# A change to a kernel

A Trainium2 kernel in Tile for eight cores. Each change is traced through the code before it is run; then its result is given, and at the end why.

## The inputs

From the reference program:

~~~python
D_MODEL = 2048
BATCH = 1
SEQ = 256
DEPTH = 1
D_MIX = D_MODEL
D_FOX = D_MIX // 2
D_HGRN = D_MIX - D_FOX
FOX_HEADS = 8
FOX_HEAD_DIM = D_FOX // FOX_HEADS
HGRN_EXPAND = 128
HGRN_HEADS = D_HGRN // HGRN_EXPAND
HGRN_DV = D_HGRN // HGRN_HEADS
D_FF = 5632
CONV_WIDTH = 3
PLE_DIM = 256
Q_BLOCK = 128
CHUNK = 64
EPS = 1e-6
OFF_FOX_K = D_FOX
OFF_FOX_V = 2 * D_FOX
OFF_FOX_F = 3 * D_FOX
OFF_HG_Q = OFF_FOX_F + FOX_HEADS
OFF_HG_F = OFF_HG_Q + D_HGRN
OFF_HG_I = OFF_HG_F + D_HGRN
OFF_HG_G = OFF_HG_I + D_HGRN
N_IN = OFF_HG_G + D_HGRN
kernel_name = 'fox_hgrn2_parallel_hybrid_block'
_drawn_inputs = setup_float32
def setup_float32(seed: int = 0) -> dict:
    key = jax.random.key(0)
    ks = jax.random.split(key, 20)
    f32 = jnp.float32
    def nrm(k, shape, fan_in):
        return jax.random.normal(k, shape, f32) * fan_in ** -0.5
    def gain(k, shape):
        return 1.0 + 0.01 * jax.random.normal(k, shape, f32)
    return {
        'x': jax.random.normal(ks[0], (BATCH, SEQ, D_MODEL), f32),
        'p': jax.random.normal(ks[1], (DEPTH, BATCH, SEQ, PLE_DIM), f32),
        'g_mix_pre': gain(ks[2], (DEPTH, D_MODEL)),
        'w_in': nrm(ks[3], (DEPTH, D_MODEL, N_IN), D_MODEL),
        'b_fox_f': jax.random.uniform(ks[4], (DEPTH, FOX_HEADS), f32, minval=1.0, maxval=4.0),
        'w_hgrn_lb': 0.1 * jax.random.normal(ks[5], (DEPTH, D_HGRN), f32),
        'g_hgrn_out': gain(ks[6], (DEPTH, HGRN_DV)),
        'w_out': nrm(ks[7], (DEPTH, D_MIX, D_MODEL), D_MIX),
        'g_mix_post': gain(ks[8], (DEPTH, D_MODEL)),
        'g_ffn_pre': gain(ks[9], (DEPTH, D_MODEL)),
        'w_up': nrm(ks[10], (DEPTH, D_MODEL, 2 * D_FF), D_MODEL),
        'conv_w': nrm(ks[11], (DEPTH, CONV_WIDTH, 2 * D_FF), CONV_WIDTH),
        'conv_b': 0.01 * jax.random.normal(ks[12], (DEPTH, 2 * D_FF), f32),
        'w_down': nrm(ks[13], (DEPTH, D_FF, D_MODEL), D_FF),
        'g_ffn_post': gain(ks[14], (DEPTH, D_MODEL)),
        'g_ple_in': gain(ks[15], (DEPTH, D_MODEL)),
        'w_ple_gate': nrm(ks[16], (DEPTH, D_MODEL, D_MODEL), D_MODEL),
        'w_ple_proj': nrm(ks[17], (DEPTH, PLE_DIM, D_MODEL), PLE_DIM),
        'g_ple_post': gain(ks[18], (DEPTH, D_MODEL)),
    }
def setup_float32(seed=0):
    import zlib
    import numpy as np
    out = dict(_drawn_inputs(seed))
    spreads = {}
    factors = {'g_mix_pre': 3.495,
     'g_hgrn_out': 34.377,
     'g_mix_post': 35.768,
     'g_ffn_pre': 40.4,
     'conv_b': 41.867,
     'g_ffn_post': 184.293,
     'g_ple_in': 175.018,
     'g_ple_post': 200.0}
    for name, (base, spread) in spreads.items():
        noise = np.random.default_rng([zlib.crc32(name.encode()), seed]).standard_normal(out[name].shape)
        drawn = base * np.exp(spread * noise) if base else spread * noise
        out[name] = __import__('jax').numpy.asarray(drawn.astype(out[name].dtype))
    for name, factor in factors.items():
        out[name] = (out[name] * factor).astype(out[name].dtype)
    return out
def setup_inputs():
    return {k: jnp.asarray(v).astype(jnp.bfloat16) for k, v in setup_float32(0).items()}
~~~

## The kernel

This version passes the check below.

~~~python
import numpy as np
import concourse.bass as bass
from concourse import mybir
ACTF = mybir.ActivationFunctionType
ALU = mybir.AluOpType
AX = mybir.AxisListType
BF = mybir.dt.bfloat16
HF = mybir.dt.float16
F32 = mybir.dt.float32
EPS = 1e-6
D = 2048
G8 = [list(range(8))]
HS = (64, 32, 16, 8, 4, 2, 1)
def input_shard_spec():
    a = ("core_a", "core_b", "hbm")
    return {
        "w_out": (None, None, a),
        "w_down": (None, a, None),
        "w_ple_gate": (None, None, a),
        "w_ple_proj": (None, None, a),
        "g_mix_post": (None, a),
        "g_ffn_pre": (None, a),
        "g_ffn_post": (None, a),
        "g_ple_in": (None, a),
        "g_ple_post": (None, a),
    }
def _constants():
    t = np.arange(128)
    s = t[:, None]
    cols = [s > t]
    for h in HS:
        mid = t - t % (2 * h) + h - 1
        lower = (t % (2 * h)) < h
        cols.append(np.where(lower, (s > t) & (s <= mid), (s > mid) & (s <= t)))
    cols.append(s <= t)
    cols.append(s < t)
    s32, t32 = np.arange(128)[:, None] % 32, np.arange(32)[None, :]
    for h in HS[2:]:
        same = (s32 // (2 * h)) == (t32 // (2 * h))
        cols.append(same & (s32 % (2 * h) < h) & (t32 % (2 * h) >= h))
    cols.append(s32 == t32)
    return np.concatenate(cols, axis=1).astype(np.uint8)
def kernel(tc, ins, outs):
    nc = tc.nc
    pid = nc.sync.partition_id()
    E = mybir.EngineType
    with (
        tc.sbuf_pool(name="sb", bufs=1) as sb,
        tc.sbuf_pool(name="wk", bufs=2) as wk,
        tc.psum_pool(name="ps", bufs=1) as pp,
        tc.manual_schedule(engines={E.PE, E.Activation, E.DVE, E.Pool, E.SP}),
    ):
        _body(tc, nc, ins, outs, pid, sb, wk, pp)
def _body(tc, nc, ins, outs, pid, sb, wk, pp):
    act, vec, pool, pe, sp = nc.scalar, nc.vector, nc.gpsimd, nc.tensor, nc.sync
    share = {"fs00": "w_hf", "fs01": "w_hf2", "fs10": "w_hq", "fs11": "w_hq2", "fr00": "w_q", "fr01": "w_q2",
             "fr10": "w_k", "fr11": "w_k2", "HP0": "Yh", "HP1": "w_if", "OT0": "w_o", "OT1": "hT0", "w_mx": "hT1",
             "w_g": "x", "aT0": "EB", "aT1": "EK", "eh": "w_hg", "ja0": "EB", "jv0": "EK", "ja1": "EQ", "jv1": "prod"}
    def S(name, shape, dt=BF):
        return sb.tile(shape, dt, name=name, tag=share.get(name, name))
    def W(name, shape, dt=BF):
        return wk.tile(shape, dt, name=name)
    def P(bank, name, shape, dt=F32):
        return pp.tile(shape, dt, name=name, tag=f"b{bank}")
    def mm(out, lhsT, rhs, start, stop):
        return pe.matmul(out, lhsT, rhs, start=start, stop=stop, skip_group_check=True)
    def after(inst, other):
        tc.add_manual_dep(inst.ins, other.ins.name,
                          mybir.DependencyInfo(mybir.DependencyClass.Sync, mybir.DependencyReason.DATA),
                          reason="placed by hand")
    epst = S("epst", [128, 1], F32)
    vec.memset(epst[:], EPS)
    def rsqrt(out, ssum, n):
        act.activation(out, ssum, ACTF.Ln, scale=1.0 / n, bias=epst[:])
        act.activation(out, out, ACTF.Exp, scale=-0.5)
    x = S("x", [128, 2, D])
    xsrc = ins["x"][0].rearrange("(a p) f -> p a f", p=128)
    act.dma_start(out=x[:, 0, :], in_=xsrc[:, 0, :])
    act.dma_start(out=x[:, 1, :], in_=xsrc[:, 1, :])
    act.preload_act_table_set("natural_log_exp_and_others")
    gv = S("gv", [21, 128])
    sp.dma_start(out=gv[0:16, :], in_=ins["g_mix_pre"][0].rearrange("(k f) -> k f", f=128))
    const = nc.inline_tensor(_constants(), name="mix_consts")
    cu8 = S("cu8", list(const.shape), mybir.dt.uint8)
    win = ins["w_in"][0].rearrange("(kt p) n -> p kt n", p=128)
    def load_in(name, off):
        t = [S(name, [128, 8, 128]), S(name + "2", [128, 8, 128])]
        for c in range(2):
            sp.dma_start(out=t[c][:], in_=win[:, 8 * c : 8 * c + 8, bass.ds(pid * 128 + off, 128)])
        return [t[k // 8][:, k % 8, :] for k in range(16)]
    w_hf = load_in("w_hf", 4104)
    sp.dma_start(out=cu8[:], in_=const[:, :])
    for i, n in enumerate(("g_ffn_pre", "g_ple_in")):
        sp.dma_start(out=gv[16 + 2 * i : 18 + 2 * i, :], in_=ins[n][0].rearrange("(k f) -> k f", f=128))
    sp.dma_start(out=gv[20:21, :], in_=ins["g_hgrn_out"][0:1, :])
    w_hq = load_in("w_hq", 3080)
    w_if = S("w_if", [128, 16, 129])
    sp.dma_start(out=w_if[:, :, 0:128], in_=win[:, :, bass.ds(pid * 128 + 5128, 128)])
    sp.dma_start(out=w_if[:, :, 128:129], in_=win[:, :, bass.ds(pid + 3072, 1)])
    bfox = S("bfox", [128, 1])
    sp.dma_start(out=bfox[:], in_=ins["b_fox_f"][0:1, bass.ds(pid, 1)].to_broadcast([128, 1]))
    w_q = load_in("w_q", 0)
    w_k = load_in("w_k", 1024)
    w_hg = load_in("w_hg", 6152)
    w_v = load_in("w_v", 2048)
    w_o = S("w_o", [128, 16, 256])
    sp.dma_start(out=w_o[:], in_=ins["w_out"][0].rearrange("(kt p) n -> p kt n", p=128))
    ident = S("ident", [128, 128])
    pool.memset(ident[:], 1.0)
    pool.affine_select(ident[:], ident[:], pattern=[[1, 128]], base=0, channel_multiplier=-1,
                       compare_op=ALU.is_equal, fill=0.0)
    identh = S("identh", [128, 128], HF)
    pool.tensor_copy(identh[:], ident[:])
    c_one = S("c_one", [128, 128])
    pool.memset(c_one[:], 1.0)
    onef = S("onef", [128, 128], F32)
    pool.memset(onef[:], 1.0)
    AT = S("AT", [128, 2, 128], HF)
    pool.memset(AT[:], 0.0)
    Yh = S("Yh", [128, 8, 256], HF)
    Yf = S("Yf", [128, 8, 256], HF)
    STm = [S(f"STm{b}", [128, 8, 3], F32) for b in range(2)]
    H = [S(f"H{b}", [128, 8, 256], HF) for b in range(2)]
    fs = [[S(f"fs{b}{p}", [128, 8, 128]) for p in range(2)] for b in range(2)]
    def gather(cc, sem, dst, src):
        inc = cc.remote_dma_broadcast_einops(dst, src, remote_sem=sem, repeat="R p f -> S p R f")
        cc.wait_inc(sem, inc, acquire=[dst])
    with tc.collective(replica_groups=G8, shared_outs=[Yh[:], Yf[:], STm[0][:], STm[1][:], H[0][:], H[1][:]],
                       sems=6) as cc:
        ss = S("ss", [128, 2, 2], F32)
        s0 = S("s0", [128, 2], F32)
        rx = S("rx", [128, 2], F32)
        pg = P(6, "pg", [128, 16], BF)
        pe.transpose(pg[:], gv[0:16, :], ident[0:16, 0:16])
        gT = S("gT", [128, 16], F32)
        for a in range(2):
            ja = S(f"ja{a}", [128, 1024])
            jv = S(f"jv{a}", [128, 1024])
            act.activation(ja[:], x[:, a, 0:1024], ACTF.Square, accum_out=ss[:, a, 0:1])
            vec.scalar_tensor_tensor(jv[:], x[:, a, 1024:2048], 1.0, x[:, a, 1024:2048], ALU.mult, ALU.mult,
                                     accum_out=ss[:, a, 1:2])
            if a == 0:
                vec.tensor_copy(gT[:], pg[:])
        hT0 = S("hT0", [128, 8, 256], HF)
        hT1 = S("hT1", [128, 8, 256], HF)
        hT = [(hT0, hT1)[k // 8][:, k % 8, :] for k in range(16)]
        ptx = [P(g, f"ptx{g}", [128, 4, 256], BF) for g in range(4)]
        for a in range(2):
            for kt in range(16):
                pe.transpose(ptx[kt // 4][:, kt % 4, 128 * a : 128 * a + 128], x[:, a, 128 * kt : 128 * kt + 128], ident[:])
        def evac(g):
            t = (hT0, hT1)[g // 2]
            k0 = 4 * (g % 2)
            if g % 2 == 0:
                vec.tensor_tensor(t[:, k0 : k0 + 4, :], ptx[g][:],
                                  gT[:, 4 * g : 4 * g + 4].unsqueeze(2).to_broadcast([128, 4, 256]), ALU.mult)
            else:
                for k in range(4):
                    act.activation(t[:, k0 + k, :], ptx[g][:, k, :], ACTF.Copy, scale=gT[:, 4 * g + k : 4 * g + k + 1])
        evac(0)
        evac(1)
        vec.tensor_tensor(s0[:], ss[:, :, 0], ss[:, :, 1], ALU.add)
        evac(2)
        evac(3)
        rsqrt(rx[:], s0[:], D)
        diag = S("diag", [128, 2, 128], F32)
        for a in range(2):
            pool.tensor_scalar(diag[:, a, :], ident[:], rx[:, a : a + 1], None, ALU.mult)
        cst = S("cst", [128, 1152])
        pool.tensor_copy(cst[:], cu8[:, 0:1152])
        c_seg = cst[:, 0:1024]
        c_pre = cst[:, 1024:1152]
        c_msk = S("c_msk", [128, 192])
        pool.tensor_copy(c_msk[:], cu8[:, 1280:1472])
        c_cau = S("c_cau", [128, 128])
        pool.tensor_scalar(c_cau[:], cu8[:, 1152:1280], -1e30, None, ALU.mult)
        bfx = S("bfx", [128, 1], F32)
        pool.tensor_copy(bfx[:], bfox[:])
        def tokmajor(bank, name, w, n):
            ps = P(bank, name, [128, 2, n])
            for kt in range(16):
                for b in range(2):
                    mm(ps[:, b, :], hT[kt][:, 128 * b : 128 * b + 128], w[kt], b == 0 and kt == 0, kt == 15)
            return ps
        def featmajor(bank, name, w):
            ps = P(bank, name, [128, 256])
            for kt in range(16):
                mm(ps[:], w[kt], hT[kt], kt == 0, kt == 15)
            return ps
        pz = tokmajor(4, "pz_hf", w_hf, 128)
        prB = P(6, "prB", [128, 2, 128])
        for a in range(2):
            mm(prB[:, a, :], onef[:], diag[:, a, :], True, True)
        rB = S("rB", [128, 256], F32)
        zt = S("zt", [128, 2, 128], F32)
        ab = S("ab", [128, 2, 128], F32)
        zm = S("zm", [128, 2, 128], F32)
        lf = S("lf", [128, 2, 128], HF)
        kk = S("kk", [128, 2, 128], HF)
        for b in range(2):
            vec.tensor_scalar(zt[:, b], pz[:, b], rx[:, b : b + 1], None, ALU.mult)
        act.activation(ab[:], zt[:], ACTF.Abs)
        act.activation(ab[:], ab[:], ACTF.Exp, scale=-1.0)
        act.activation(ab[:], ab[:], ACTF.Ln, bias=1.0)
        vec.tensor_scalar(zm[:], zt[:], 0.0, -1.0, ALU.max, ALU.mult)
        vec.tensor_copy(rB[:], prB[:].rearrange("p a t -> p (a t)"))
        vec.scalar_tensor_tensor(lf[:], zt[:], 0.0, ab[:], ALU.min, ALU.subtract)
        vec.tensor_tensor(zm[:], zm[:], ab[:], ALU.subtract)
        act.activation(kk[:], zm[:], ACTF.Exp)
        ps_hq = featmajor(7, "ps_hq", w_hq)
        qT = S("qT", [128, 2, 128], HF)
        vec.tensor_tensor(qT[:].rearrange("p b t -> p (b t)"), ps_hq[:], rB[:], ALU.mult)
        EB = S("EB", [128, 2, 8, 128], HF)
        for b in range(2):
            for c in range(2):
                pD = P(2 * b + c, f"pD{b}{c}", [128, 512])
                if b == 1 and c == 0:
                    mm(pD[:, 0:128], lf[:, b, :], c_pre, True, True)
                    mm(pD[:, 128:512], lf[:, b, :], c_seg[:, 128:512], True, True)
                else:
                    mm(pD[:], lf[:, b, :], c_seg[:, 512 * c : 512 * c + 512], True, True)
                act.activation(EB[:, b, 4 * c : 4 * c + 4, :].rearrange("p l t -> p (l t)"), pD[:], ACTF.Exp)
        pkT = P(4, "pkT", [128, 2, 128], HF)
        for b in range(2):
            pe.transpose(pkT[:, b, :], kk[:, b, :], identh[:])
        kT = S("kT", [128, 2, 128], HF)
        vec.tensor_copy(kT[:], pkT[:])
        EK = S("EK", [128, 2, 8, 128], HF)
        EQ = S("EQ", [128, 2, 8, 128], HF)
        for b in range(2):
            for c in range(2):
                for dst, src, skip in ((EK, kT, 1), (EQ, qT, 0)):
                    l0 = 1 if c == 0 and b == skip else 4 * c
                    l1 = 4 * c + 4
                    vec.tensor_tensor(dst[:, b, l0:l1, :], EB[:, b, l0:l1, :],
                                      src[:, b, :].unsqueeze(1).to_broadcast([128, l1 - l0, 128]), ALU.mult)
        pz_if = tokmajor(5, "pz_if", [w_if[:, k, :] for k in range(16)], 129)
        iv = S("iv", [128, 2, 128], HF)
        zf = S("zf", [128, 2], F32)
        fa = S("fa", [128, 2], F32)
        lff = S("lff", [128, 2], HF)
        for b in range(2):
            act.activation(iv[:, b], pz_if[:, b, 0:128], ACTF.Copy, scale=rx[:, b : b + 1])
        for b in range(2):
            vec.tensor_scalar(zf[:, b : b + 1], pz_if[:, b, 128:129], rx[:, b : b + 1], bfx[:], ALU.mult, ALU.add)
        act.activation(fa[:], zf[:], ACTF.Abs)
        act.activation(fa[:], fa[:], ACTF.Exp, scale=-1.0)
        act.activation(fa[:], fa[:], ACTF.Ln, bias=1.0)
        vec.tensor_scalar(zf[:], zf[:], 0.0, -1.0, ALU.min, ALU.mult)
        vec.tensor_tensor(lff[:], zf[:], fa[:], ALU.add)
        ps_q = featmajor(6, "ps_q", w_q)
        fq = S("fq", [128, 256], HF)
        vec.scalar_tensor_tensor(fq[:], ps_q[:], float(128 ** -0.5), rB[:], ALU.mult, ALU.mult)
        pAd = P(1, "pAd", [128, 2, 6, 32])
        for b in range(2):
            for g in range(4):
                sl = slice(32 * g, 32 * g + 32)
                mm(pAd[sl, b, 5, :], kT[:, b, sl], qT[:, b, sl], True, True)
                for l in range(5):
                    mm(pAd[sl, b, l, :], EK[:, b, 3 + l, sl], EQ[:, b, 3 + l, sl], True, True)
        pA = P(0, "pA", [128, 3, 128])
        for b in range(2):
            mm(pA[0:64, 1 + b, 64:128], EK[:, b, 1, 0:64], EQ[:, b, 1, 64:128], True, True)
            mm(pA[0:32, 1 + b, 32:64], EK[:, b, 2, 0:32], EQ[:, b, 2, 32:64], True, True)
            mm(pA[64:96, 1 + b, 96:128], EK[:, b, 2, 64:96], EQ[:, b, 2, 96:128], True, True)
        mm(pA[:, 0, :], EK[:, 0, 0, :], EQ[:, 1, 0, :], True, True)
        prod = S("prod", [128, 2, 192], F32)
        red = S("red", [128, 2, 32], F32)
        vec.tensor_tensor(prod[:], pAd[:].rearrange("p b l t -> p b (l t)"),
                          c_msk[:].unsqueeze(1).to_broadcast([128, 2, 192]), ALU.mult)
        vec.tensor_reduce(red[:], prod[:].rearrange("p b (l t) -> p b t l", l=6), AX.X, ALU.add)
        A01 = S("A01", [128, 128], HF)
        act.copy(AT[0:64, :, 64:128], pA[0:64, 1:3, 64:128])
        act.copy(AT[0:32, :, 32:64], pA[0:32, 1:3, 32:64])
        act.copy(AT[64:96, :, 96:128], pA[64:96, 1:3, 96:128])
        act.copy(A01[:], pA[:, 0, :])
        for g in range(4):
            sl = slice(32 * g, 32 * g + 32)
            (pool.tensor_copy if g == 0 else act.copy if g == 1 else vec.tensor_copy)(
                AT[sl, :, 32 * g : 32 * g + 32], red[sl, :, :])
        pS = P(3, "pS", [128, 384])
        bc = lambda b: lff[:, b : b + 1].to_broadcast([128, 128])
        mm(pS[:, 0:128], bc(0), c_pre, True, False)
        mm(pS[:, 128:256], bc(0), c_pre, False, False)
        mm(pS[:, 256:384], bc(0), c_one[:], False, False)
        mm(pS[:, 256:384], bc(1), c_pre, False, False)
        mm(pS[:, 0:128], ident[:], c_cau[:], False, False)
        mm(pS[:, 256:384], ident[:], c_cau[:], False, False)
        ps_k = featmajor(2, "ps_k", w_k)
        fk = S("fk", [128, 256], HF)
        vec.tensor_tensor(fk[:], ps_k[:], rB[:], ALU.mult)
        pO = P(0, "pO", [128, 2, 128])
        mm(pO[:, 0, :], iv[:, 0, :], AT[:, 0, :], True, True)
        mm(pO[:, 1, :], iv[:, 0, :], A01[:], False, False)
        mm(pO[:, 1, :], iv[:, 1, :], AT[:, 1, :], False, True)
        mm(pS[:, 0:128], fq[:, 0:128], fk[:, 0:128], False, True)
        mm(pS[:, 128:384], fq[:, 128:256], fk[:], False, True)
        osq = S("osq", [128, 256])
        pO_ = pO[:].rearrange("p b t -> p (b t)")
        act.activation(osq[:], pO_, ACTF.Square)
        pR = P(1, "pR", [128, 256])
        mm(pR[:], c_one[:], osq[:], True, True)
        nmx = S("nmx", [128, 2], F32)
        sm = S("sm", [128, 2], F32)
        Pr = S("Pr", [128, 384], HF)
        rng = (slice(0, 128), slice(128, 384))
        for b in range(2):
            vec.tensor_reduce(nmx[:, b : b + 1], pS[:, rng[b]], AX.X, ALU.max, negate=True)
        for b in range(2):
            act.activation(Pr[:, rng[b]], pS[:, rng[b]], ACTF.Exp, bias=nmx[:, b : b + 1], accum_out=sm[:, b : b + 1])
        vec.reciprocal(sm[:], sm[:])
        for b in range(2):
            vec.tensor_scalar(Pr[:, rng[b]], Pr[:, rng[b]], sm[:, b : b + 1], None, ALU.mult)
        ro = S("ro", [128, 256], F32)
        act.activation(ro[:], pR[:], ACTF.Ln, scale=1.0 / 128, bias=epst[:])
        pg2 = P(6, "pg2", [128, 21], BF)
        pe.transpose(pg2[:], gv[:], ident[0:21, 0:21])
        gT2 = S("gT2", [128, 5], F32)
        vec.tensor_copy(gT2[:], pg2[:, 16:21])
        ps_hg = featmajor(4, "ps_hg", w_hg)
        pPT = P(5, "pPT", [128, 3, 128], HF)
        for j in range(3):
            pe.transpose(pPT[:, j, :], Pr[:, 128 * j : 128 * j + 128], identh[:])
        PT = S("PT", [128, 3, 128], HF)
        gg = S("gg", [128, 256], F32)
        ge = S("ge", [128, 256], F32)
        vec.tensor_tensor(gg[:], ps_hg[:], rB[:], ALU.mult)
        act.activation(ge[:], gg[:], ACTF.Abs)
        act.activation(ge[:], ge[:], ACTF.Exp, scale=-1.0)
        act.activation(ge[:], ge[:], ACTF.Ln, bias=1.0)
        vec.tensor_copy(PT[:], pPT[:])
        gs = S("gs", [128, 256], F32)
        vec.scalar_tensor_tensor(gs[:], gg[:], gT2[:, 4:5], pO_, ALU.mult, ALU.mult)
        vec.scalar_tensor_tensor(ge[:], gg[:], 0.0, ge[:], ALU.min, ALU.subtract)
        vec.scalar_tensor_tensor(ro[:], ro[:], -0.5, ge[:], ALU.mult, ALU.add)
        act.activation(ro[:], ro[:], ACTF.Exp)
        yhg = S("yhg", [128, 256], HF)
        vec.tensor_tensor(yhg[:], gs[:], ro[:], ALU.mult)
        gather(cc, cc.sems[0], Yh[:], yhg[:])
        pz_v = tokmajor(7, "pz_v", w_v, 128)
        vv = S("vv", [128, 2, 128], HF)
        for b in range(2):
            act.activation(vv[:, b], pz_v[:, b], ACTF.Copy, scale=rx[:, b : b + 1])
        pY = P(2, "pY", [128, 2, 128])
        mm(pY[:, 0, :], vv[:, 0, :], PT[:, 0, :], True, True)
        mm(pY[:, 1, :], vv[:, 0, :], PT[:, 1, :], False, False)
        mm(pY[:, 1, :], vv[:, 1, :], PT[:, 2, :], False, True)
        yfx = S("yfx", [128, 256], HF)
        y_done = vec.tensor_copy(yfx[:], pY[:].rearrange("p b t -> p (b t)"))
        gather(cc, cc.sems[1], Yf[:], yfx[:])
        def load(gate, out, in_):
            d = sp.dma_start(out=out, in_=in_)
            after(d, gate)
        w_u = S("w_u", [128, 16, 2, 704])
        usrc = ins["w_up"][0].rearrange("(kt p) n -> p kt n", p=128)
        def load_u(gate, q0, q1):
            for q in range(q0, q1):
                k = 2 * (q // 2)
                load(gate, w_u[:, k : k + 2, q % 2, :], usrc[:, k : k + 2, bass.ds(pid * 704 + 5632 * (q % 2), 704)])
        xo = S("xo", [128, 2, 256])
        load(y_done, xo[:], xsrc[:, :, bass.ds(pid * 256, 256)])
        gp = {n: S(n, [128, 256]) for n in ("g_mix_post", "g_ffn_post", "g_ple_post")}
        load(y_done, gp["g_mix_post"][:], ins["g_mix_post"][0:1, :].to_broadcast([128, 256]))
        load_u(y_done, 0, 2)
        cwr = S("cwr", [8, 704])
        for half in range(2):
            cols = bass.ds(pid * 704 + 5632 * half, 704)
            load(y_done, cwr[3 * half : 3 * half + 3, :], ins["conv_w"][0][:, cols])
            load(y_done, cwr[6 + half : 7 + half, :], ins["conv_b"][0:1, cols])
        pt = S("pt", [128, 2, 256])
        load(y_done, pt[:], ins["p"][0, 0].rearrange("(a p) f -> p a f", p=128))
        w_pr = S("w_pr", [128, 2, 256])
        load(y_done, w_pr[:], ins["w_ple_proj"][0].rearrange("(k p) n -> p k n", p=128))
        load_u(y_done, 2, 4)
        def stats(b, name, src, gpost, res):
            st = S(f"st_{name}{b}", [128, 3], F32)
            mg = S(f"mg_{name}{b}", [128, 256], F32)
            j1, j2, j3 = (W(f"j{i}", [128, 256]) for i in range(3))
            m = vec.tensor_tensor(mg[:], src, gpost, ALU.mult)
            act.activation(j1[:], src, ACTF.Square, accum_out=st[:, 0:1])
            vec.scalar_tensor_tensor(j2[:], mg[:], 2.0, res, ALU.mult, ALU.mult, accum_out=st[:, 1:2])
            act.activation(j3[:], mg[:], ACTF.Square, accum_out=st[:, 2:3])
            return st, mg, m
        def post_rstd(b, name, ST):
            rd = S(f"rd_{name}{b}", [128, 3], F32)
            r = S(f"r_{name}{b}", [128, 2], F32)
            vec.tensor_reduce(rd[:], ST[:].rearrange("p r f -> p f r"), AX.X, ALU.add)
            rsqrt(r[:, 0:1], rd[:, 0:1], D)
            return rd, r
        def pre_rstd(b, name, rd, r, ssq):
            q = S(f"q_{name}{b}", [128, 1], F32)
            vec.scalar_tensor_tensor(q[:], rd[:, 2:3], r[:, 0:1], rd[:, 1:2], ALU.mult, ALU.add)
            vec.scalar_tensor_tensor(q[:], q[:], r[:, 0:1], ssq, ALU.mult, ALU.add)
            rsqrt(r[:, 1:2], q[:], D)
            return q
        def residual(b, name, mg, r, res, dt=F32):
            h = S(f"h_{name}{b}", [128, 256], dt)
            vec.scalar_tensor_tensor(h[:], mg[:], r[:, 0:1], res, ALU.mult, ALU.add)
            return h
        def featurize(b, name, t, gpre, bank, dt, idn):
            pT = P(bank, f"pT_{name}{b}", [128, 2, 128], dt)
            o = S(f"o_{name}{b}", [128, 2, 128], dt)
            for m in range(2):
                pe.transpose(pT[:, m, :], t[:, 128 * m : 128 * m + 128], idn[:])
            d = vec.tensor_tensor(o[:], pT[:], gpre.unsqueeze(2).to_broadcast([128, 2, 128]), ALU.mult)
            return o, d
        def project(b):
            pM = P(5 + b, f"pM{b}", [128, 256])
            for half, Y in ((1, Yh), (0, Yf)):
                for k in range(8):
                    mm(pM[:], Y[:, k, 128 * b : 128 * b + 128], w_o[:, 8 * half + k, :],
                       half == 1 and k == 0, half == 0 and k == 7)
            st, mg, m = stats(b, "m", pM[:], gp["g_mix_post"][:], xo[:, b, :])
            gather(cc, cc.sems[2 + b], STm[b][:], st[:])
            return mg, m
        def mix_norm(b, mg, rd, r):
            q = pre_rstd(b, "m", rd, r, s0[:, b : b + 1])
            h = residual(b, "m", mg, r, xo[:, b, :])
            hn = S(f"hn{b}", [128, 256], HF)
            vec.tensor_scalar(hn[:], h[:], r[:, 1:2], None, ALU.mult)
            o, d = featurize(b, "m", hn, gT2[:, 0:2], 5 + b, HF, identh)
            gather(cc, cc.sems[4 + b], H[b][:], o[:].rearrange("p m t -> p (m t)"))
            return h, q, d
        mg0, m0 = project(0)
        load_u(m0, 4, 8)
        rd0, r0 = post_rstd(0, "m", STm[0])
        mg1, m1 = project(1)
        h1, q1 = [None] * 2, [None] * 2
        h1[0], q1[0], d0 = mix_norm(0, mg0, rd0, r0)
        load_u(d0, 8, 16)
        pcw = P(0, "pcw", [128, 6, 8], BF)
        for j in range(5):
            pe.transpose(pcw[:, j, :], cwr[:, 128 * j : 128 * j + 128], ident[0:8, 0:8])
        pe.transpose(pcw[0:64, 5, :], cwr[:, 640:704], ident[0:8, 0:8])
        pe.transpose(pcw[64:128, 5, :], cwr[:, 640:704], ident[0:8, 0:8])
        rd1, r1 = post_rstd(1, "m", STm[1])
        cw = S("cw", [128, 11, 4], F32)
        cwp = cw[:, 0:10, :].rearrange("p (j two) f -> p two j f", two=2)
        h1[1], q1[1], d1 = mix_norm(1, mg1, rd1, r1)
        for half in range(2):
            vec.tensor_copy(cwp[:, half, :, 0:3], pcw[:, 0:5, 3 * half : 3 * half + 3])
            vec.tensor_copy(cwp[:, half, :, 3:4], pcw[:, 0:5, 6 + half : 7 + half])
            sl = slice(64 * half, 64 * half + 64)
            vec.tensor_copy(cw[sl, 10, 0:3], pcw[sl, 5, 3 * half : 3 * half + 3])
            vec.tensor_copy(cw[sl, 10, 3:4], pcw[sl, 5, 6 + half : 7 + half])
        w_d = S("w_d", [128, 6, D])
        dsrc = ins["w_down"][0]
        for j in range(6):
            n = 64 if j == 5 else 128
            load(d1, w_d[0:n, j, :], dsrc[128 * j : 128 * j + n, :])
        w_g = S("w_g", [128, 16, 256])
        gsrc = ins["w_ple_gate"][0].rearrange("(kt p) n -> p kt n", p=128)
        for q in range(2):
            load(d1, w_g[:, 8 * q : 8 * q + 8, :], gsrc[:, 8 * q : 8 * q + 8, :])
        for n in ("g_ffn_post", "g_ple_post"):
            load(d1, gp[n][:], ins[n][0:1, :].to_broadcast([128, 256]))
        w_mx = S("w_mx", [128, 16, 128])
        for q in range(8):
            for half in range(2):
                pool.tensor_copy(w_mx[:, 2 * q : 2 * q + 2, 64 * half : 64 * half + 64],
                                 w_u[:, 2 * q : 2 * q + 2, half, 640:704])
    hal = S("hal", [128, 11, 2], F32)
    hc = S("hc", [128, 11, 2], F32)
    hm = S("hm", [128, 11], F32)
    aT = [S(f"aT{b}", [128, 6, 128]) for b in range(2)]
    ubank = ((0, 1, 2), (3, 4, 7))
    NS = (4, 4, 3)
    pU = [[P(ubank[b][i], f"pU{b}{i}", [128, 4, 128]) for i in range(3)] for b in range(2)]
    def up_mm(b, slot, kt):
        w = w_mx[:, kt, :] if slot == 10 else w_u[:, kt, slot % 2, 128 * (slot // 2) : 128 * (slot // 2) + 128]
        mm(pU[b][slot // 4][:, slot % 4, :], w, H[b][:, kt // 2, 128 * (kt % 2) : 128 * (kt % 2) + 128],
           kt == 0 and slot % 4 == 0, kt == 15)
    def up(b, KO):
        for kt in range(KO):
            for slot in range(10):
                up_mm(b, slot, kt)
        for i in range(3):
            for kt in range(KO, 16):
                for slot in range(4 * i, min(4 * i + 4, 10)):
                    up_mm(b, slot, kt)
        for kt in range(16):
            up_mm(b, 10, kt)
    def conv(b, i):
        n = NS[i]
        if b == 0:
            vec.tensor_copy(hal[:, 4 * i : 4 * i + n, :], pU[0][i][:, 0:n, 126:128])
        for slot in range(4 * i, 4 * i + n):
            u = pU[b][i][:, slot % 4, :]
            cb = W(f"cb{slot % 2}", [128, 128], F32)
            act.activation(cb[:], u, ACTF.Identity, scale=cw[:, slot, 2:3], bias=cw[:, slot, 3:4])
            vec.scalar_tensor_tensor(cb[:, 1:128], u[:, 0:127], cw[:, slot, 1:2], cb[:, 1:128], ALU.mult, ALU.add)
            vec.scalar_tensor_tensor(cb[:, 2:128], u[:, 0:126], cw[:, slot, 0:1], cb[:, 2:128], ALU.mult, ALU.add)
            if b == 1:
                vec.tensor_tensor(cb[:, 0:2], cb[:, 0:2], hc[:, slot, :], ALU.add)
            if slot == 10:
                um = W("um", [64, 128], F32)
                vec.tensor_copy(um[:], cb[64:128, :])
                sg = W("sg", [128, 128], F32)
                act.activation(sg[0:64, :], cb[0:64, :], ACTF.Silu)
                pool.tensor_tensor(aT[b][0:64, 5, :], sg[0:64, :], um[:], ALU.mult)
            elif slot % 2 == 0:
                sg = W("sg", [128, 128], F32)
                act.activation(sg[:], cb[:], ACTF.Silu)
            else:
                pool.tensor_tensor(aT[b][:, slot // 2, :], sg[:], cb[:], ALU.mult)
    up(0, 12)
    ppT = P(5, "ppT", [128, 2, 256], BF)
    for k in range(2):
        for a in range(2):
            pe.transpose(ppT[:, k, 128 * a : 128 * a + 128], pt[:, a, 128 * k : 128 * k + 128], ident[:])
    pT = S("pT", [128, 2, 256])
    vec.tensor_copy(pT[:], ppT[:])
    act.preload_act_table_set("silu_and_others")
    for i in range(3):
        conv(0, i)
    pool.tensor_tensor(hc[:, :, 0], hal[:, :, 1], cw[:, :, 1], ALU.mult)
    pool.tensor_tensor(hm[:], hal[:, :, 0], cw[:, :, 0], ALU.mult)
    pool.tensor_tensor(hc[:, :, 0], hc[:, :, 0], hm[:], ALU.add)
    pool.tensor_tensor(hc[:, :, 1], hal[:, :, 1], cw[:, :, 0], ALU.mult)
    up(1, 12)
    pE = P(6, "pE", [128, 2, 256])
    for b in range(2):
        for k in range(2):
            mm(pE[:, b, :], pT[:, k, 128 * b : 128 * b + 128], w_pr[:, k, :], b == 0 and k == 0, b == 1 and k == 1)
    eh = S("eh", [128, 2, 256], F32)
    act.copy(eh[:], pE[:])
    fr = [[S(f"fr{b}{p}", [128, 8, 128]) for p in range(2)] for b in range(2)]
    STf = [S(f"STf{b}", [128, 8, 3], F32) for b in range(2)]
    HP = [S(f"HP{b}", [128, 8, 256]) for b in range(2)]
    STz = [S(f"STz{b}", [128, 8, 1], F32) for b in range(2)]
    OT = [S(f"OT{b}", [128, 8, 256]) for b in range(2)]
    dbank = ((0, 1, 2, 5), (3, 4, 7, 6))
    flat = [t[:] for u in (fr[0], fr[1], STf, HP, STz, OT) for t in u]
    with tc.collective(replica_groups=G8, shared_outs=flat, sems=12) as cc:
        def down(b, c):
            pd = P(dbank[b][c], f"pd{b}{c}", [128, 8, 64])
            for j in range(6):
                np_ = 64 if j == 5 else 128
                mm(pd[:].rearrange("p r f -> p (r f)"), aT[b][0:np_, j, :],
                   w_d[0:np_, j, :].rearrange("p (r q f) -> p q r f", r=8, q=4)[:, c], j == 0, j == 5)
            return pd
        def evacuate(b, c, pd):
            c2 = 64 * (c % 2)
            (act.copy if c % 2 else vec.tensor_copy)(fs[b][c // 2][:, :, c2 : c2 + 64], pd[:])
            if c % 2:
                p = c // 2
                sem = cc.sems[2 * b + p]
                inc = cc.remote_dma_broadcast_einops(fr[b][p][:], fs[b][p][:], remote_sem=sem,
                                                     rearrange="R P S F -> S P R F")
                cc.wait_inc(sem, inc, acquire=[fr[b][p][:]])
        def reduced(b):
            pF = P(dbank[b][0], f"pF{b}", [128, 256])
            for p in range(2):
                for r in range(8):
                    mm(pF[:, 128 * p : 128 * p + 128], ident[:], fr[b][p][:, r, :], p == 0 and r == 0, r == 7)
            return pF
        def ff_stats(b, pF):
            st, mg, _ = stats(b, "f", pF[:], gp["g_ffn_post"][:], h1[b][:])
            gather(cc, cc.sems[4 + b], STf[b][:], st[:])
            return mg
        def ple_in(b, mg):
            rd, r = post_rstd(b, "f", STf[b])
            hb = residual(b, "fb", mg, r, h1[b][:], BF)
            pre_rstd(b, "f", rd, r, q1[b][:])
            o, _ = featurize(b, "f", hb, gT2[:, 2:4], dbank[b][1], BF, ident)
            gather(cc, cc.sems[6 + b], HP[b][:], o[:].rearrange("p m t -> p (m t)"))
            h2 = residual(b, "f", mg, r, h1[b][:])
            return h2, r
        def ple_mm(b):
            pG = P(dbank[b][2], f"pG{b}", [128, 256])
            for kt in range(16):
                mm(pG[:], HP[b][:, kt // 2, 128 * (kt % 2) : 128 * (kt % 2) + 128], w_g[:, kt, :], kt == 0, kt == 15)
            return pG
        def ple_gate(b, pG, r):
            t = S(f"t_z{b}", [128, 256], F32)
            u = S(f"u_z{b}", [128, 256], F32)
            z = S(f"z{b}", [128, 256], F32)
            jz = W("j0", [128, 256])
            st = S(f"st_z{b}", [128, 1], F32)
            act.activation(t[:], pG[:], ACTF.Abs, scale=r[:, 1:2])
            vec.tensor_scalar(u[:], pG[:], r[:, 1:2], 0.0, ALU.mult, ALU.min)
            act.activation(t[:], t[:], ACTF.Exp, scale=-1.0)
            act.activation(t[:], t[:], ACTF.Ln, bias=1.0)
            vec.tensor_tensor(t[:], u[:], t[:], ALU.subtract)
            act.activation(t[:], t[:], ACTF.Exp)
            vec.tensor_tensor(z[:], t[:], eh[:, b, :], ALU.mult)
            act.activation(jz[:], z[:], ACTF.Square, accum_out=st[:])
            gather(cc, cc.sems[8 + b], STz[b][:], st[:])
            vec.tensor_tensor(z[:], z[:], gp["g_ple_post"][:], ALU.mult)
            return z
        def finish(b, z, h2):
            rd = S(f"rd_z{b}", [128, 1], F32)
            r = S(f"r_z{b}", [128, 1], F32)
            ot = S(f"ot{b}", [128, 256])
            vec.tensor_reduce(rd[:], STz[b][:].rearrange("p r f -> p f r"), AX.X, ALU.add)
            rsqrt(r[:], rd[:], D)
            vec.scalar_tensor_tensor(ot[:], z[:], r[:], h2[:], ALU.mult, ALU.add)
            gather(cc, cc.sems[10 + b], OT[b][:], ot[:])
            sp.dma_start(out=outs[0][0][128 * b : 128 * b + 128, :], in_=OT[b][:].rearrange("p r f -> p (r f)"))
        conv(1, 0)
        conv(1, 1)
        pdA = [down(0, c) for c in range(4)]
        evacuate(0, 0, pdA[0])
        evacuate(0, 1, pdA[1])
        conv(1, 2)
        act.preload_act_table_set("natural_log_exp_and_others")
        evacuate(0, 2, pdA[2])
        evacuate(0, 3, pdA[3])
        pdB = [down(1, 0), down(1, 1)]
        evacuate(1, 0, pdB[0])
        evacuate(1, 1, pdB[1])
        pF0 = reduced(0)
        pdB += [down(1, 2), down(1, 3)]
        mgA = ff_stats(0, pF0)
        evacuate(1, 2, pdB[2])
        evacuate(1, 3, pdB[3])
        h2A, rA = ple_in(0, mgA)
        pF1 = reduced(1)
        mgB = ff_stats(1, pF1)
        pGA = ple_mm(0)
        h2B, rB_ = ple_in(1, mgB)
        zA = ple_gate(0, pGA, rA)
        pGB = ple_mm(1)
        finish(0, zA, h2A)
        zB = ple_gate(1, pGB, rB_)
        finish(1, zB, h2B)
~~~

## The check

Each version is built for the chip and then run in the instruction-level simulator with its race detector on. The run must end, and the outputs must be finite and agree with the reference within bounds. A version can fail by a data race, a semaphore race, a deadlock, NaN or inf, wrong values, a read of memory that it has not written, or a refusal by the build. The simulator fills memory that was never written with NaN and refuses most reads of bytes that still belong to an earlier tile. Tile gives a tile its slot at its first write; tiles of one tag take their slots in the order in which the code first writes them, while other ready work may be reordered; a deadlock over slots is found when the kernel is built. The race detector takes semaphore waits and drains, with what follows from them, as order. Queue order serves between TensorE's matmuls and transposes, except in the row-tile case below; on another engine it does not order a compute instruction's write after an earlier compute instruction's read, whatever the distance. It also counts as data races, when nothing orders them, two engines on one PSUM bank and 32-partition quadrant, reads included; two matmuls from different row tiles of one tiling mode into one bank and quadrant; and two Pool instructions in which different Q7 cores both read or both write the same 16 partitions, the cores being counted from each operand's start partition. A wait on an engine's compute instruction covers its earlier compute instructions. Most reads of SBUF or PSUM bytes last written under another tensor's name are refused, padding included.

## Change 1, to the kernel above

~~~diff
--- before.py
+++ after.py
@@ -55,7 +55,8 @@
     act, vec, pool, pe, sp = nc.scalar, nc.vector, nc.gpsimd, nc.tensor, nc.sync
     share = {"fs00": "w_hf", "fs01": "w_hf2", "fs10": "w_hq", "fs11": "w_hq2", "fr00": "w_q", "fr01": "w_q2",
              "fr10": "w_k", "fr11": "w_k2", "HP0": "Yh", "HP1": "w_if", "OT0": "w_o", "OT1": "hT0", "w_mx": "hT1",
-             "w_g": "x", "aT0": "EB", "aT1": "EK", "eh": "w_hg", "ja0": "EB", "jv0": "EK", "ja1": "EQ", "jv1": "prod"}
+             "w_g": "x", "aT0": "EB", "aT1": "EK", "eh": "w_hg", "ja0": "EB", "jv0": "EK", "ja1": "EQ", "jv1": "prod",
+             "uc0": "EQ", "uc1": "cst", "cb0": "w_v", "cb1": "w_v2"}
     def S(name, shape, dt=BF):
         return sb.tile(shape, dt, name=name, tag=share.get(name, name))
     def W(name, shape, dt=BF):
@@ -480,29 +481,34 @@
                     up_mm(b, slot, kt)
         for kt in range(16):
             up_mm(b, 10, kt)
-    def conv(b, i):
+    cbs = {}
+    def conv_head(b, i):
         n = NS[i]
+        lo = 4 * i
+        uc = S(f"uc{(3 * b + i) % 2}", [128, 4, 128], F32)
+        cb = S(f"cb{(3 * b + i) % 2}", [128, 4, 128], F32)
+        cbs[b, i] = cb
+        act.copy(uc[:, 0:n, :], pU[b][i][:, 0:n, :])
+        for s in range(n):
+            act.activation(cb[:, s, :], uc[:, s, :], ACTF.Identity, scale=cw[:, lo + s, 2:3], bias=cw[:, lo + s, 3:4])
         if b == 0:
-            vec.tensor_copy(hal[:, 4 * i : 4 * i + n, :], pU[0][i][:, 0:n, 126:128])
-        for slot in range(4 * i, 4 * i + n):
-            u = pU[b][i][:, slot % 4, :]
-            cb = W(f"cb{slot % 2}", [128, 128], F32)
-            act.activation(cb[:], u, ACTF.Identity, scale=cw[:, slot, 2:3], bias=cw[:, slot, 3:4])
-            vec.scalar_tensor_tensor(cb[:, 1:128], u[:, 0:127], cw[:, slot, 1:2], cb[:, 1:128], ALU.mult, ALU.add)
-            vec.scalar_tensor_tensor(cb[:, 2:128], u[:, 0:126], cw[:, slot, 0:1], cb[:, 2:128], ALU.mult, ALU.add)
-            if b == 1:
-                vec.tensor_tensor(cb[:, 0:2], cb[:, 0:2], hc[:, slot, :], ALU.add)
-            if slot == 10:
-                um = W("um", [64, 128], F32)
-                vec.tensor_copy(um[:], cb[64:128, :])
-                sg = W("sg", [128, 128], F32)
-                act.activation(sg[0:64, :], cb[0:64, :], ACTF.Silu)
-                pool.tensor_tensor(aT[b][0:64, 5, :], sg[0:64, :], um[:], ALU.mult)
-            elif slot % 2 == 0:
-                sg = W("sg", [128, 128], F32)
-                act.activation(sg[:], cb[:], ACTF.Silu)
-            else:
-                pool.tensor_tensor(aT[b][:, slot // 2, :], sg[:], cb[:], ALU.mult)
+            pool.tensor_copy(hal[:, lo : lo + n, :], uc[:, 0:n, 126:128])
+        for s in range(n):
+            vec.scalar_tensor_tensor(cb[:, s, 1:128], uc[:, s, 0:127], cw[:, lo + s, 1:2], cb[:, s, 1:128], ALU.mult, ALU.add)
+            vec.scalar_tensor_tensor(cb[:, s, 2:128], uc[:, s, 0:126], cw[:, lo + s, 0:1], cb[:, s, 2:128], ALU.mult, ALU.add)
+        if b == 1:
+            vec.tensor_tensor(cb[:, 0:n, 0:2], cb[:, 0:n, 0:2], hc[:, lo : lo + n, :], ALU.add)
+    def conv_tail(b, i):
+        cb = cbs[b, i]
+        sg = W("sg", [128, 2, 128], F32)
+        act.activation(sg[:], cb[:, 0 : 3 : 2, :], ACTF.Silu)
+        if i == 2:
+            um = W("um", [64, 128], F32)
+            vec.tensor_copy(um[:], cb[64:128, 2, :])
+            pool.tensor_tensor(aT[b][:, 4, :], sg[:, 0, :], cb[:, 1, :], ALU.mult)
+            vec.tensor_tensor(aT[b][0:64, 5, :], sg[0:64, 1, :], um[:], ALU.mult)
+        else:
+            pool.tensor_tensor(aT[b][:, 2 * i : 2 * i + 2, :], sg[:], cb[:, 1:4:2, :], ALU.mult)
     up(0, 12)
     ppT = P(5, "ppT", [128, 2, 256], BF)
     for k in range(2):
@@ -511,8 +517,12 @@
     pT = S("pT", [128, 2, 256])
     vec.tensor_copy(pT[:], ppT[:])
     act.preload_act_table_set("silu_and_others")
-    for i in range(3):
-        conv(0, i)
+    conv_head(0, 0)
+    conv_head(0, 1)
+    conv_tail(0, 0)
+    conv_head(0, 2)
+    conv_tail(0, 1)
+    conv_tail(0, 2)
     pool.tensor_tensor(hc[:, :, 0], hal[:, :, 1], cw[:, :, 1], ALU.mult)
     pool.tensor_tensor(hm[:], hal[:, :, 0], cw[:, :, 0], ALU.mult)
     pool.tensor_tensor(hc[:, :, 0], hc[:, :, 0], hm[:], ALU.add)
@@ -597,13 +607,16 @@
             vec.scalar_tensor_tensor(ot[:], z[:], r[:], h2[:], ALU.mult, ALU.add)
             gather(cc, cc.sems[10 + b], OT[b][:], ot[:])
             sp.dma_start(out=outs[0][0][128 * b : 128 * b + 128, :], in_=OT[b][:].rearrange("p r f -> p (r f)"))
-        conv(1, 0)
-        conv(1, 1)
+        conv_head(1, 0)
+        conv_head(1, 1)
+        conv_tail(1, 0)
+        conv_head(1, 2)
+        conv_tail(1, 1)
+        conv_tail(1, 2)
+        act.preload_act_table_set("natural_log_exp_and_others")
         pdA = [down(0, c) for c in range(4)]
         evacuate(0, 0, pdA[0])
         evacuate(0, 1, pdA[1])
-        conv(1, 2)
-        act.preload_act_table_set("natural_log_exp_and_others")
         evacuate(0, 2, pdA[2])
         evacuate(0, 3, pdA[3])
         pdB = [down(1, 0), down(1, 1)]
~~~

### Trace

1. The diff, in order.
 - `share` gains `uc0`→`EQ`, `uc1`→`cst`, `cb0`→`w_v`, `cb1`→`w_v2`.
 - `conv` splits into `conv_head` and `conv_tail`. ScalarE copies PSUM `pU[b][i]` to `uc`, writes `cb` from `uc`, VectorE updates `cb`, Pool writes `hal`; the tail writes `sg`, `um`, `aT`.
 - The b=0 calls become head 0, head 1, tail 0, head 2, tail 1, tail 2.
 - The b=1 calls take the same order, all before `down(0, c)`; the table preload moves ahead of `pdA`.

2. Slot sizes. `uc` and `cb` are [128,4,128] F32: 4·128·4 = 2048 bytes per partition. `EQ` is [128,2,8,128] HF = 4096 bytes and `ja1` also uses it. `cst` is [128,1152] BF = 2304 bytes. `w_v` and `w_v2` are [128,8,128] BF = 2048 bytes each. All fit, so tag sizes do not grow. In the `wk` pool, `cb0` and `cb1` (512 bytes, two slots each) go away and `sg` grows from 512 to 1024 bytes, two slots: net −2048+1024. Space shrinks.

3. Does a name collide with its tag? `S("uc0")` uses tag `EQ` in pool `sb`. `cb0` was formerly a `wk` tag; now it is an `sb` tag through `share`. No other `cb0` remains in `sb`.

4. Allocation order, bufs=1. The index (3b+i)%2 gives for b=0: 0,1,0; for b=1: 1,0,1. So `uc0` is created at (0,0), (0,2), (1,1); `uc1` at (0,1), (1,0), (1,2). The b=0 order is head00 (slot 0), head01 (slot 1), tail00 reading `cb0`, head02 (slot 0, must await tail00's reads), tail01, tail02. Each slot's next first write comes after the previous tile's last reader in code. For b=1: head10 takes slot 1, whose previous user (0,1) was read last by tail01, earlier. head11 takes slot 0, last read by tail02, earlier. tail10 precedes head12 (slot 1). No read of a tile comes after its successor's first write, so no slot cycle arises from these tags.

5. Are the earlier users of the borrowed tags finished? `EQ` is read last by the `pAd`/`pA` matmuls. `cst` is read through `c_seg` and `c_pre`; the last is the `pS` matmul `mm(pS[:, 256:384], bc(1), c_pre, ...)`. `c_one`, `c_cau` and `c_msk` are separate. `w_v` and `w_v2` are read by `tokmajor(7, "pz_v", ...)`. All are traced before `up(0, 12)`, so each slot is released by TensorE readers preceding the conv, and Tile adds the waits. None of the four tags is used by a later tile: `fs`, `fr`, `HP`, `OT`, `aT` use other tags (`aT0`→`EB`, `aT1`→`EK`). Nothing else claims them.

6. Do remote writes touch these slots? `shared_outs` lists `fr`, `STf`, `HP`, `STz`, `OT`, on `w_q`, `w_q2`, `w_k`, `w_k2`, `Yh`, `w_if`, `w_o`, `hT0` and own tags. None is `EQ`, `cst`, `w_v`, `w_v2`. Local ordering suffices.

7. Reads before writes. head (b,2) has n=3: `uc[:, 0:3]` and `cb[:, 0:3]` are written; slot 3 is not. tail with i=2 reads `cb[:, 0:3:2, :]` = slots 0 and 2, `cb[:, 1]` and `cb[64:128, 2]`, all written. For i<2 `cb[:, 0:3:2]` gives 0, 2 and `cb[:, 1:4:2]` gives 1, 3, both of size two. `sg` is [128,2,128], matching.

8. Slot mapping. i=0: slots 0..3, gates 0 and 2, values 1 and 3, to `aT[:, 0:2]`. The old rule put slots 0/1 in `aT[0]` and 2/3 in `aT[1]`: the same. i=1: slots 4..7 to `aT[2:4]`. i=2: slots 8, 9 to `aT[4]`, slot 10 to `aT[0:64, 5]` from `sg[0:64, 1]` and `um` = `cb[64:128, 2]`. Equal to before. Rows 64–127 of `aT[:, 5]` stay unwritten, and `down` reads only `0:np_` with 64 for j=5.

9. Convolution values. The Identity activation covers all 128 columns with tap 2 and bias; the shifted adds follow with taps 1 and 0 from `uc`. `hc` is added to `cb[:, 0:n, 0:2]` with `hc[:, lo:lo+n, :]`, both [128,n,2]. For i=2, lo=8, n=3: slots 8..10, within 11. The in-place operands start at identical addresses. Values remain fp32 as before.

10. Legality. `act.copy` reads one PSUM bank: `pU` is [128,4,128] F32 = 2048 bytes. The Pool copy reads `uc`, in SBUF. Do VectorE's two SBUF inputs start in different quadrants? `uc` and `cb` start at partition 0; `sg[0:64]` and `um` start at 0; the single-input copy `cb[64:128]` into `um` moves 64 partitions across quadrants, as the old line did. Pool `tensor_tensor` outputs bf16 from two fp32 inputs, as before.

11. Pool and Q7 cores. Every new Pool instruction spans 128 partitions from start 0, so core k serves 16k..16k+15 of each operand. The removed Pool multiply used 64 partitions, also from 0. `hal` is written by Pool and then read by Pool for `hc`: aligned partitions, and Tile tracks the dependency besides.

12. PSUM conflict between engines. Formerly VectorE and ScalarE both read `pU`; now only `act.copy` does. Bank reuse: b=1 `pU1` uses banks 3, 4, 7; `pE` bank 6; `pd0c` banks 0, 1, 2, 5; `pd1c` banks 3, 4, 7, 6. `pdA[3]` waits for `ppT` in bank 5, evacuated by `pT`. `pd10` in bank 3 awaits head(1,0)'s copy, earlier. `evacuate(1, 2)` and `(1, 3)` follow in order.

13. Queue order under `manual_schedule`: could a cycle form across engines? ScalarE: head00 (copy and four Identities), head01, Silu of tail00, which needs VectorE on `cb0` from head00; VectorE in turn needs only ScalarE's earlier lines. head02's copy into `uc0` waits for VectorE head00 reads and the Pool `hal` copy; its `cb0` write waits for the Pool multiply of tail00, which needs the Silu just before. Pool: `hal` 0, `hal` 1, multiply 0, `hal` 2, multiply 1, multiply 2, `hc`. Every wait points backward in program order. For b=1, VectorE's `hc` add needs Pool's four lines, all earlier. TensorE's `up(1, 12)` is independent.

14. `sg` ring of two: tail00, tail01, tail02, then tail10. Each third `sg` waits for the multiply two tails back, including VectorE's multiply at i=2. `um` likewise. All backward.

15. `aT` WAW: Pool writes `[:, 4, :]` and VectorE `[0:64, 5, :]`, disjoint bytes. The first writes of `aT0` (tag `EB`) and `aT1` (`EK`) follow their readers, the `pA` matmuls; `ja0`/`jv0` precede.

16. Tables: the preload of `silu_and_others` precedes the heads; Identity and Copy were already run under it, Silu too. The second preload follows tail12's Silu and precedes `act.copy` evacuations and Exp/Ln. No Silu follows it.

17. Is `eh`'s ScalarE copy placed between tail02 and head10 disturbed? It reads bank 6, written by `pE` after `up(1, 12)`, and no TensorE line waits on later ScalarE work there.

18. Weighing: the riskiest new access is the first write of `uc1` over `cst` and of `cb0` over `w_v`, closed by all their reads being traced before `up(0, 12)`. The slot rotation closes through tail00 preceding head02 and tail10 preceding head12. No fault was found; the forecast is that this version passes.

Verdict before the run: it passes the check (chance of passing: 88 in 100).

### Result

The version passed the check.

## Why change 1 passed

A near version deadlocked:

~~~text
concourse.bass_interp.DeadlockException: Deadlock detected!
Tile uc1_1250 (needed by I-1252, InstTensorCopy from kernel.py::491) is waiting for a slot of tag 'hT0' of pool 'sb' (bufs=1); all of that tag's slots are held by OT1_1247.
If the tiles on a line above must be live at the same time, raise bufs= for their tag or give some of them another tag.
Core 0, ins I-1253, InstActivation from kernel.py::493 deadlocked waiting for instruction I-1252, InstTensorCopy from kernel.py::491 to complete in instruction I-1253
Core 0, ins I-1254, InstActivation from kernel.py::493 deadlocked waiting for instruction I-1252, InstTensorCopy from kernel.py::491 to complete in instruction I-1254
[cut]
~~~

From that version to this one:

~~~diff
--- before.py
+++ after.py
@@ -57,5 +57,5 @@
              "fr10": "w_k", "fr11": "w_k2", "HP0": "Yh", "HP1": "w_if", "OT0": "w_o", "OT1": "hT0", "w_mx": "hT1",
              "w_g": "x", "aT0": "EB", "aT1": "EK", "eh": "w_hg", "ja0": "EB", "jv0": "EK", "ja1": "EQ", "jv1": "prod",
-             "uc0": "EQ", "uc1": "hT0", "cb0": "w_v", "cb1": "w_v2"}
+             "uc0": "EQ", "uc1": "cst", "cb0": "w_v", "cb1": "w_v2"}
     def S(name, shape, dt=BF):
         return sb.tile(shape, dt, name=name, tag=share.get(name, name))
~~~

The easiest place to break was the tag given to `uc1`. It is first written three times, and the last two, in `conv_head(1, 0)` and `conv_head(1, 2)`, come inside the second collective. `"OT1": "hT0"` is in that collective's `shared_outs=flat`. The line that keeps this right is `"uc1": "cst"`: apart from `uc1`, only the constant tile `cst` uses that tag. Its last reader, the `pS` matmul with `c_pre`, stands well before the heads, and neither collective's `shared_outs` holds it.

The near version differs only in `"uc1": "hT0"`. Its message says `uc1_1250` waits for tag `hT0`, bufs=1, held by `OT1_1247`. So `OT1` had the slot before this `uc1` was written. I-1252 is likely the `act.copy` into `uc` of `conv_head(1, 0)`, and I-1253 and I-1254 the Identity lines that read it. `OT1` is used up only by the output DMA of `finish(1, zB, h2B)`, which needs `aT1` and so that very head: a cycle. That one slot of a tag with bufs=1 serves one tile at a time comes from the message. The `gather` that fills `OT1` stands after the heads in the code, so the slot was not taken there; that `OT1` takes it when the collective with `shared_outs=flat` is opened is inferred. The build found it, so no program reached a chip.

The trace in hindsight. The forecast was right. Steps 5 and 6 decided it: the four borrowed tags have no later claimant, and no `shared_outs` tile sits on them; step 6 even lists `hT0` among the occupied ones.

Step 15 is false: "follow their readers, the `pA` matmuls" holds for `EK` only. `EB` is read by the `vec.tensor_tensor` lines that write `EK` and `EQ`; those still precede `aT0`.

Step 14 is false in "`um` likewise": `um` is written twice, at i=2 for each b, on two slots, so it never waits for a slot.

The result settles for the checker the slot rotation of step 4 and the cross-engine order of step 13.

To carry over. When scratch tiles borrow a tag with bufs=1, list every other tile of that tag, including a collective's `shared_outs`, and check that none takes the slot before the scratch's last first write while its own last use depends on that scratch.
